# A change to a kernel

A Trainium2 kernel in raw Bass. Each change is traced through the code before it is run; then its result is given, and at the end why.

## The inputs

From the reference program:

~~~python
D_MODEL = 1024
BATCH = 1
SEQ = 1024
DEPTH = 1
DEC_BATCH = 1
DEC_SEQ = 32
PAST_LEN = 128
CHUNK = 64
Q_BLOCK = 128
RMS_EPS = 1e-6
NEG_INF = -1e30
MLA_HEADS = 8
QK_NOPE = 64
QK_ROPE = 32
QK_DIM = QK_NOPE + QK_ROPE
V_DIM = 64
Q_LORA = 256
KV_LORA = 128
ROPE_BASE = 10000.0
ATTN_SCALE = QK_DIM ** -0.5
RWKV_HEADS = 8
RWKV_HEAD = 64
RWKV_DIM = RWKV_HEADS * RWKV_HEAD
W_LORA = 64
A_LORA = 64
G_LORA = 128
LN_X_EPS = 64e-5
N_BRANCH = 2
BRANCH_DIM = 512
MLA_COLS = Q_LORA + KV_LORA + QK_ROPE
RWKV_COLS = 3 * RWKV_DIM + W_LORA + A_LORA + G_LORA
GATE_COLS = N_BRANCH * D_MODEL
IN_COLS = MLA_COLS + RWKV_COLS + GATE_COLS
N_GROUPS = 4
EXPERTS_PER_GROUP = 8
N_EXPERTS = N_GROUPS * EXPERTS_PER_GROUP
EXPERT_FF = 256
TOP_K = 2
MOE_BLOCK = 128
kernel_name = "hybrid_mla_rwkv7_hiermoe_stream_step"
~~~

The reference program's inputs, by name, type and shape:

~~~text
x_prompt: float32 [1, 1024, 1024]
x_sample: float32 [1, 32, 1024]
cache_kv_latent: float32 [1, 1, 128, 128]
cache_k_rope: float32 [1, 1, 128, 32]
state_wkv: float32 [1, 1, 8, 64, 64]
state_shift: float32 [1, 1, 1, 1792]
norm_mix_g: float32 [1, 1024]
w_in: float32 [1, 1024, 4256]
q_norm_g: float32 [1, 256]
w_uq: float32 [1, 256, 8, 96]
kv_norm_g: float32 [1, 128]
w_ukv: float32 [1, 128, 8, 128]
q_head_norm_g: float32 [1, 96]
k_head_norm_g: float32 [1, 96]
rwkv_mu: float32 [1, 1792]
rwkv_w0: float32 [1, 512]
rwkv_w2: float32 [1, 64, 512]
rwkv_a0: float32 [1, 512]
rwkv_a2: float32 [1, 64, 512]
rwkv_g2: float32 [1, 128, 512]
rwkv_k_k: float32 [1, 512]
rwkv_k_a: float32 [1, 512]
rwkv_r_k: float32 [1, 8, 64]
rwkv_lnx_g: float32 [1, 512]
rwkv_lnx_b: float32 [1, 512]
w_out: float32 [1, 2, 512, 1024]
norm_ffn_g: float32 [1, 1024]
w_router_group: float32 [1, 1024, 4]
b_router_group: float32 [1, 4]
w_router_expert: float32 [1, 1024, 4, 8]
b_router_expert: float32 [1, 4, 8]
w_expert_gate: float32 [1, 32, 1024, 256]
w_expert_up: float32 [1, 32, 1024, 256]
w_expert_down: float32 [1, 32, 256, 1024]
~~~

## The kernel

This version passes the check below. Parts that the changes do not touch are left out, as marked.

~~~python
import math
from contextlib import ExitStack
import concourse.bass as bass
from concourse import mybir
F32 = mybir.dt.float32
I32 = mybir.dt.int32
U32 = mybir.dt.uint32
ALU = mybir.AluOpType
ACT = mybir.ActivationFunctionType
AX = mybir.AxisListType.X
P = 128
D = 1024
# ... lines 13 to 18 left out
H, NOPE, ROPE, VD = 8, 64, 32, 64
HALF = ROPE // 2
QK = NOPE + ROPE
QL, KL = 256, 128
MLA = QL + KL + ROPE
# ... lines 24 to 26 left out
ZC = 1792
ZT = ZC // P
# ... lines 29 to 56 left out
def goes_on(eng, sem):
    eng.sem_inc(sem, 1)
# ... lines 59 to 64 left out
def prime(eng, sems):
    for s in sems:
        if not s.name.endswith("_step"):
            eng.sem_inc(s, START)
# ... lines 69 to 73 left out
def mixing_consts(early, io):
    n = early["consts"]
    return ((n["wa2"][:], io["wa2"]), (n["g2"][:], io["g2"]), (n["ident"][:], io["ident"]), (n["vecs"][:], io["vecs"]),
            (n["ln"][:, 0, :], io["rwkv_lnx_g"].partition_broadcast(P)), (n["ln"][:, 1, :], io["rwkv_lnx_b"].partition_broadcast(P)),
            (n["same_head"][:], io["same_head"]), (n["causal"][:], io["causal"]), (n["first"][:], io["first"]),
            (n["merge_mask"][:], io["merge_mask"]), (n["state_given"][:], io["wkv0"]))
def inputs_stage(nc, io, early, held, block):
    HK = H * QK // 2
    with ExitStack() as c:
# ... lines 83 to 96 left out
        g_lat = sb("g_lat", [P, QL + KL])
        g_head = sb("g_head", [P, 2, QK])
        mu = sb("mu", [P, ZT])
        shift_in = sb("shift_in", [P, ZT])
        trigs = sb("trigs", [P, NT + 1, ROPE])
# ... lines 102 to 106 left out
        z = [sb(f"z{j}", [P, ZT, P + 1]) for j in range(2)]
        zlast = sb("zlast", [P, 2, ZT])
        zm = sb("zm", [P, ZT, P])
        p1 = sb("p1", [P, MLA])
        p1sq = sb("p1sq", [P, QL])
        ms = sb("ms", [P, 2])
        cn = sb("cn", [P, QL + KL])
# ... lines 114 to 122 left out
        (w_in, wq_in, wkv_in, shift_consts_in, first_in, past_in, consts_in, ones_set, dve_step, inputs_over,
         x_squared, r_ms, r_root, r_ready, spread_done, h_ready, z_done, z_copied, zm_ready, row_kept,
         p1_done, p1_copied, lat_ss, lat_ms, lat_root, c_ready, cT_done, cT_copied, qkv_done, qkv_copied, head_ms, head_root,
         qk_ready, qkT_done, qkT_copied, lat_stored, v_stored, qk_stored, zm_stored, shift_stored) = (sem(n) for n in (
             "w_in wq_in wkv_in shift_consts_in first_in past_in consts_in ones_set dve_step inputs_over "
             "x_squared r_ms r_root r_ready spread_done h_ready z_done z_copied zm_ready row_kept "
             "p1_done p1_copied lat_ss lat_ms lat_root c_ready cT_done cT_copied qkv_done qkv_copied head_ms head_root "
             "qk_ready qkT_done qkT_copied lat_stored v_stored qk_stored zm_stored shift_stored").split())
        x_in, xT_in, h_stored = ([sem(f"{n}{j}") for j in range(2)] for n in ("x_in", "xT_in", "h_stored"))
        wz_in = [sem(f"wz_in{n}") for n in range(4)]
        GROUPS = [(g, min(4, ZT - g)) for g in range(0, ZT, 4)]
        NG_Z = len(GROUPS)
        PAST_T = -1
        turn = lambda t: t + 1
        heads_of = lambda t: slice(H if t == PAST_T else 0, 2 * H)
        turns_before = lambda t: 0 if t == PAST_T else 2 + 4 * t
        TURNED_BANKS = {PAST_T: ((6, 0), (7, 4)), NT - 1: ((4, 0), (5, 4), (P1_BANK, 8), (C_BANK, 12))}
        turned_banks = lambda t: TURNED_BANKS.get(t, ((4, 0), (5, 4), (6, 8), (7, 12)))
        def store_qk(sp, t):
            sp.wait_ge(qkT_copied, turns_before(t + 1))
            if t != PAST_T:
                sp.dma_start(io["qT_d"][t], qkT[:, 0:H, :]).then_inc(qk_stored, 16)
            sp.dma_start(io["kT_d"][t if t >= 0 else PAST_TILE], qkT[:, H:, :]).then_inc(qk_stored, 16)
        def store_zm(sp, t):
            sp.wait_ge(zm_ready, t + 1)
            sp.dma_start(io["zm_d"][t], zm[:]).then_inc(zm_stored, 16)
        def turn_heads(pe, t):
            pe.wait_ge(qk_ready, turn(t) + 1)
            first = H if t == PAST_T else 0
            for b, h in turned_banks(t):
                for j in range(4):
                    mm = pe.transpose(banks[b][0:QK, j * P:(j + 1) * P], qk[:, first + h + j, :], ident[:])
                mm.then_inc(qkT_done, 1)
        def store_last_row(sp):
            for g in range(2):
                sp.wait_ge(row_kept, g + 1)
                sp.dma_start(io["shift"][g], zlast[:, g, :]).then_inc(shift_stored, 16)
        def all_stored(sp):
            sp.wait_ge(h_stored[0], 16 * ((NT + 1) // 2))
            sp.wait_ge(h_stored[1], 16 * (NT // 2))
            sp.wait_ge(lat_stored, 32 * NT)
            sp.wait_ge(v_stored, 16 * (NT + 1))
            sp.wait_ge(qk_stored, 16 + 32 * NT)
            sp.wait_ge(zm_stored, 16 * NT)
            sp.wait_ge(shift_stored, 32)
            sp.sem_inc(inputs_over, 1)
        last = dict(sems=sems, over=inputs_over, mixed=(zm_ready, NT), z_copied=(z_copied, NG_Z * NT), z_done=(z_done, NG_Z * NT), zm_stored=(zm_stored, 16 * (NT - 1)),
                    kv_copied=(qkv_copied, turn(NT)), turned_copied=(qkT_copied, turns_before(NT)),
                    store_z=lambda sp: store_zm(sp, NT - 1), store_heads=lambda sp: store_qk(sp, NT - 1),
                    store_row=store_last_row, stored=all_stored, turn_heads=lambda pe: turn_heads(pe, NT - 1))
        @block.sync
        def _(sp):
            def load_x(t):
                if t >= 2:
                    sp.wait_ge(x_squared, t - 1)
                sp.dma_start(x[t % 2][:], io["x"][t]).then_inc(x_in[t % 2], 16)
            def load_xT(t):
                if t >= 2:
                    sp.wait_ge(h_ready, t - 1)
                sp.dma_start(xT[t % 2][:], io["xT"][t]).then_inc(xT_in[t % 2], 16)
            def store_h(t):
                sp.wait_ge(h_ready, t + 1)
                sp.dma_start(io["hT_d"][t], hT[t % 2][:]).then_inc(h_stored[t % 2], 16)
            def store_latents(t):
                sp.wait_ge(c_ready, turn(t) + 1)
                sp.dma_start(io["lat"][t], cn[:, QL:]).then_inc(lat_stored, 16)
                sp.dma_start(io["kpe"][t], kpe[:]).then_inc(lat_stored, 16)
            def store_v(t):
                sp.wait_ge(qkv_copied, turn(t) + 1)
                sp.dma_start(io["v_d"][t if t >= 0 else PAST_TILE], v[:]).then_inc(v_stored, 16)
            def load_for_mixing():
                sp.wait_ge(h_stored[0], 16)
                sp.wait_ge(h_stored[1], 16)
                sp.wait_ge(zm_stored, 16)
                for dst, src in mixing_consts(early, io):
                    sp.dma_start(dst, src).then_inc(early["consts_in"], 16)
                sp.dma_start(early["zm"][0], io["zm_d"][0]).then_inc(early["zm_in0"], 16)
                sp.dma_start(early["hT"][0][:], io["hT_d"][0]).then_inc(early["hT_in0"], 16)
                sp.dma_start(early["wg"][0][:], io["w_gates"][:, :, 0:512]).then_inc(early["wg_in0"], 16)
            def load_wz(n):
                g, k = GROUPS[n]
                sp.dma_start(wz[:, :, g * P:(g + k) * P], io["w_z"][:, :, g * P:(g + k) * P]).then_inc(wz_in[n], 16)
            load_x(0)
            sp.dma_start(ident[:], io["ident"]).then_inc(first_in, 16)
            load_xT(0)
            sp.dma_start(g_mix[:], io["norm_mix_g"]).then_inc(first_in, 16)
            sp.dma_start(cn[:, QL:], io["past_lat"]).then_inc(past_in, 16)
# ... lines 210 to 229 stand in the diff
            store_v(PAST_T)
            store_qk(sp, PAST_T)
            for t in range(NT):
                store_latents(t)
                if t + 1 < NT:
                    store_h(t + 1)
                if t + 3 < NT:
                    load_x(t + 3)
                    load_xT(t + 3)
                if t >= 1:
                    store_zm(sp, t - 1)
                store_v(t)
                if t < NT - 1:
                    store_qk(sp, t)
                if t == NT - 3:
                    load_for_mixing()
        @block.gpsimd
        def _(pool):
            pool.memset(z[0][:, :, 0:1], 0.0)
            pool.memset(ones[:], 1.0).then_inc(ones_set, 1)
        @block.vector
        def _(dve):
            step = InOrder(dve, dve_step)
            def root_mean(t):
                dve.wait_ge(x_squared, t + 1)
                dve.tensor_scalar(rs[:, t:t + 1], rs[:, t:t + 1], 1.0 / D, EPS, ALU.mult, ALU.add).then_inc(r_ms, 1)
                dve.wait_ge(r_root, t + 1)
                step(dve.reciprocal(rs[:, t:t + 1], rs[:, t:t + 1]))
                if t >= 1:
                    dve.wait_ge(spread_done, t)
                dve.tensor_scalar(diag[:], ident[:], rs[:, t:t + 1], None, ALU.mult).then_inc(r_ready, 1)
            def normed(t):
                b = t % 2
                dve.wait_ge(xT_in[b], 16 * (t // 2 + 1))
                step(dve.tensor_tensor(xT[b][:], xT[b][:], spread(g_mix[:].unsqueeze(2), [P, DC, P]), ALU.mult))
                dve.wait_ge(spread_done, t + 1)
                if t >= 2:
                    dve.wait_ge(z_done, NG_Z * (t - 1))
                    dve.wait_ge(h_stored[b], 16 * (t // 2))
                dve.tensor_tensor(hT[b][:], xT[b][:], spread(banks[C_BANK][:, 0:P].unsqueeze(1), [P, DC, P]),
                                  ALU.mult).then_inc(h_ready, 1)
            def shifted(t):
                b = t % 2
                zt = z[b]
                cols = P if t < NT - 1 else DEC
                mixed = zm[:, :, 0:cols]
                dve.wait_ge(z_copied, NG_Z * (t + 1))
                if t < NT - 2:
                    dve.tensor_copy(z[1 - b][:, :, 0:1], zt[:, :, P:])
                elif t == NT - 2:
                    dve.tensor_copy(z[1 - b][:, :, 0], shift_in[:])
                if t >= 1:
                    dve.wait_ge(zm_stored, 16 * t)
                step(dve.tensor_tensor(mixed, zt[:, :, 0:cols], zt[:, :, 1:cols + 1], ALU.subtract))
                step(dve.tensor_tensor(mixed, mixed, spread(mu[:].unsqueeze(2), [P, ZT, cols]), ALU.mult))
                if t == NT - 2:
                    dve.tensor_copy(zlast[:, 0, :], zt[:, :, P]).then_inc(row_kept, 1)
                if t == NT - 1:
                    dve.tensor_copy(zlast[:, 1, :], zt[:, :, DEC]).then_inc(row_kept, 1)
                dve.tensor_tensor(mixed, mixed, zt[:, :, 1:cols + 1], ALU.add).then_inc(zm_ready, 1)
            def latent_squares(t):
                dve.wait_ge(lat_ss, 2 * (t + 1))
                step(dve.tensor_scalar(ms[:, 0:1], ms[:, 0:1], 1.0 / QL, EPS, ALU.mult, ALU.add))
                dve.tensor_scalar(ms[:, 1:2], ms[:, 1:2], 1.0 / KL, EPS, ALU.mult, ALU.add).then_inc(lat_ms, 1)
            def latents(t):
                trig = trigs[:, t, :]
                cos, sin = trig[:, 0:HALF], trig[:, HALF:]
                dve.wait_ge(lat_root, t + 1)
                step(dve.reciprocal(ms[:], ms[:]))
                dve.wait_ge(cT_done, turn(t))
                if t >= 1:
                    dve.wait_ge(lat_stored, 32 * t)
                dve.scalar_tensor_tensor(cn[:, 0:QL], p1[:, 0:QL], ms[:, 0:1], g_lat[:, 0:QL], ALU.mult, ALU.mult)
                dve.scalar_tensor_tensor(cn[:, QL:], p1[:, QL:QL + KL], ms[:, 1:2], g_lat[:, QL:], ALU.mult, ALU.mult)
                x1, x2 = p1[:, QL + KL:QL + KL + HALF], p1[:, QL + KL + HALF:]
                for n, (a, b) in enumerate(((x1, cos), (x2, sin), (x1, sin), (x2, cos))):
                    ins = dve.tensor_tensor(rk[:, n, :], a, b, ALU.mult)
                step(ins)
                dve.tensor_tensor(kpe[:, 0:HALF], rk[:, 0, :], rk[:, 1, :], ALU.subtract)
                dve.tensor_tensor(kpe[:, HALF:], rk[:, 2, :], rk[:, 3, :], ALU.add).then_inc(c_ready, 1)
            def heads_normed(t):
                hs = heads_of(t)
                n_heads = 2 * H - hs.start
                dve.wait_ge(qkv_copied, turn(t) + 1)
                dve.wait_ge(c_ready, turn(t) + 1)
                ins = dve.tensor_copy(qk[:, H:, NOPE:], spread(kpe[:].unsqueeze(1), [P, H, ROPE]))
                if t != PAST_T:
                    trig = trigs[:, t, :]
                    cos8, sin8 = (spread(a.unsqueeze(1), [P, H, HALF]) for a in (trig[:, 0:HALF], trig[:, HALF:]))
                    x1, x2 = qk[:, 0:H, NOPE:NOPE + HALF], qk[:, 0:H, NOPE + HALF:]
                    for n, (a, b) in enumerate(((x1, cos8), (x2, sin8), (x1, sin8), (x2, cos8))):
                        ins = dve.tensor_tensor(rt[:, n], a, b, ALU.mult)
                    step(ins)
                    dve.tensor_tensor(x1, rt[:, 0], rt[:, 1], ALU.subtract)
                    ins = dve.tensor_tensor(x2, rt[:, 2], rt[:, 3], ALU.add)
                step(ins)
                step(dve.tensor_tensor(qksq[:, hs], qk[:, hs], qk[:, hs], ALU.mult))
                step(dve.tensor_reduce(hms[:, hs], qksq[:, hs], AX, ALU.add))
                dve.tensor_scalar(hms[:, hs], hms[:, hs], 1.0 / QK, EPS, ALU.mult, ALU.add).then_inc(head_ms, 1)
                dve.wait_ge(head_root, turn(t) + 1)
                step(dve.reciprocal(hms[:, hs], hms[:, hs]))
                step(dve.tensor_tensor(qksq[:, hs], qk[:, hs], spread(hms[:, hs].unsqueeze(2), [P, n_heads, QK]), ALU.mult))
                if t != PAST_T:
# ... lines 333 to 343 stand in the diff
            latent_squares(0)
            root_mean(1)
            for t in range(NT):
                latents(t)
                if t + 1 < NT:
                    normed(t + 1)
                if t == 1:
                    dve.wait_ge(shift_consts_in, 32)
                if t >= 1:
                    shifted(t - 1)
                if t + 2 < NT:
                    root_mean(t + 2)
                heads_normed(t)
                if t + 1 < NT:
                    latent_squares(t + 1)
            shifted(NT - 1)
        @block.scalar
        def _(act):
            def square(t):
                act.wait_ge(x_in[t % 2], 16 * (t // 2 + 1))
                act.activation(x[t % 2][:], x[t % 2][:], ACT.Square, accum_out=rs[:, t:t + 1]).then_inc(x_squared, 1)
            def root(t):
                act.wait_ge(r_ms, t + 1)
                act.activation(rs[:, t:t + 1], rs[:, t:t + 1], ACT.Sqrt).then_inc(r_root, 1)
            def copy_p1(t):
                act.wait_ge(p1_done, t + 1)
                act.wait_ge(c_ready, turn(t))
                act.activation(p1[:], banks[P1_BANK][:, 0:MLA], ACT.Copy).then_inc(p1_copied, 1)
                act.wait_ge(p1_copied, t + 1)
                act.activation(p1sq[:], p1[:, 0:QL], ACT.Square, accum_out=ms[:, 0:1]).then_inc(lat_ss, 1)
                act.wait_ge(lat_ss, 2 * t + 1)
                act.activation(p1sq[:, 0:KL], p1[:, QL:QL + KL], ACT.Square, accum_out=ms[:, 1:2]).then_inc(lat_ss, 1)
            def latent_root(t):
                act.wait_ge(lat_ms, t + 1)
                act.activation(ms[:], ms[:], ACT.Sqrt).then_inc(lat_root, 1)
            def copy_z(t, n):
                g, k = GROUPS[n]
                act.wait_ge(z_done, NG_Z * t + n + 1)
                if t >= 2:
                    act.wait_ge(zm_ready, t - 1)
                act.activation(z[t % 2][:, g:g + k, 1:], banks[Z_BANKS[n % 2]][:, 0:k * P].rearrange("p (a b) -> p a b", a=k),
                               ACT.Copy).then_inc(z_copied, 1)
            def copy_cT(t):
                act.wait_ge(cT_done, turn(t) + 1)
                a = 2 if t == PAST_T else 0
                act.activation(cT[:, a:, :], banks[C_BANK][:, a * P:3 * P].rearrange("p (a b) -> p a b", b=P),
                               ACT.Copy).then_inc(cT_copied, 1)
            def copy_qkv(t):
                act.wait_ge(qkv_done, turn(t) + 1)
                if t != PAST_T:
                    act.wait_ge(qkT_done, turns_before(t))
                    act.wait_ge(v_stored, 16 * turn(t))
                for n in range(2):
                    heads = slice(HB * n, HB * n + HB)
                    if t != PAST_T:
                        act.activation(qk[:, heads, :], banks[Q_BANKS[n]][:, 0:HK], ACT.Copy)
                    kv = banks[KV_BANKS[n]][:].rearrange("p (h d) -> p h d", h=HB)
                    act.activation(qk[:, H + HB * n:H + HB * n + HB, 0:NOPE], kv[:, :, 0:NOPE], ACT.Copy)
                    ins = act.activation(v[:, heads, :], kv[:, :, NOPE:], ACT.Copy)
                ins.then_inc(qkv_copied, 1)
            def head_roots(t):
                act.wait_ge(head_ms, turn(t) + 1)
                hs = heads_of(t)
                act.activation(hms[:, hs], hms[:, hs], ACT.Sqrt).then_inc(head_root, 1)
            def copy_turned(t):
                if t != PAST_T:
                    act.wait_ge(qk_stored, 16 + 32 * t)
                first = H if t == PAST_T else 0
# ... lines 412 to 419 stand in the diff
            copy_p1(0)
            latent_root(0)
            square(1)
            root(1)
            for t in range(NT):
                copy_z(t, 0)
                if t == 0:
                    copy_turned(PAST_T)
                copy_cT(t)
                if t + 2 < NT:
                    square(t + 2)
                    root(t + 2)
                copy_z(t, 1)
                copy_qkv(t)
                copy_z(t, 2)
                head_roots(t)
                copy_z(t, 3)
                if t + 1 < NT:
                    copy_p1(t + 1)
                    latent_root(t + 1)
                copy_turned(t)
        @block.tensor
        def _(pe):
            def spread_root(t):
                pe.wait_ge(r_ready, t + 1)
                if t >= 1:
                    pe.wait_ge(cT_copied, turn(t - 1))
                pe.matmul(banks[C_BANK][:, 0:P], ones[:], diag[:], start=True, stop=True).then_inc(spread_done, 1)
            def project(t):
                pe.wait_ge(h_ready, t + 1)
                if t >= 1:
                    pe.wait_ge(p1_copied, t)
                for k in range(DC):
                    mm = pe.matmul(banks[P1_BANK][:, 0:MLA], hT[t % 2][:, k, :], w[:, k, :], start=(k == 0), stop=(k == DC - 1))
                mm.then_inc(p1_done, 1)
            def project_z(t, n):
                g, k = GROUPS[n]
                if t == 0:
                    pe.wait_ge(wz_in[n], 16)
                if NG_Z * t + n >= 2:
                    pe.wait_ge(z_copied, NG_Z * t + n - 1)
                for j in range(k):
                    for i in range(DC):
                        if t < NT - 1:
                            mm = pe.matmul(banks[Z_BANKS[n % 2]][:, j * P:(j + 1) * P], wz[:, i, (g + j) * P:(g + j + 1) * P],
                                           hT[t % 2][:, i, :], start=(i == 0), stop=(i == DC - 1))
                            continue
                        for q in (slice(0, P // 2), slice(P // 2, P)):
                            mm = pe.matmul(banks[Z_BANKS[n % 2]][q, j * P:j * P + DEC], wz[:, i, (g + j) * P:(g + j + 1) * P][:, q],
                                           hT[t % 2][:, i, 0:DEC], start=(i == 0), stop=(i == DC - 1))
                mm.then_inc(z_done, 1)
            def turn_latents(t):
                pe.wait_ge(c_ready, turn(t) + 1)
                if 0 <= t < NT - 1:
                    pe.wait_ge(h_ready, t + 2)
                for n in range(2 if t == PAST_T else 0, 3):
                    mm = pe.transpose(banks[C_BANK][:, n * P:(n + 1) * P], cn[:, n * P:(n + 1) * P], ident[:])
                mm.then_inc(cT_done, 1)
            def heads(t):
                pe.wait_ge(cT_copied, turn(t) + 1)
                if t != PAST_T:
                    pe.wait_ge(qkT_copied, turns_before(t))
                for n in range(2):
                    if t != PAST_T:
                        for k in range(2):
                            pe.matmul(banks[Q_BANKS[n]][:, 0:HK], cT[:, k, :], wq[:, k, n * HK:(n + 1) * HK],
                                      start=(k == 0), stop=(k == 1))
                    mm = pe.matmul(banks[KV_BANKS[n]][:], cT[:, 2, :], wkv[:, n * 512:(n + 1) * 512], start=True, stop=True)
# ... lines 488 to 496 stand in the diff
            project(0)
            project_z(0, 0)
            turn_heads(pe, PAST_T)
            spread_root(1)
            for t in range(NT):
                if t >= 1:
                    if t + 1 < NT:
                        spread_root(t + 1)
                    project_z(t, 0)
                turn_latents(t)
                project_z(t, 1)
                if t == 0:
                    pe.wait_ge(wq_in, 16)
                heads(t)
                project_z(t, 2)
                project_z(t, 3)
                if t + 1 < NT:
                    project(t + 1)
                    turn_heads(pe, t)
    return last
def mixing(nc, io, early, held, inputs, hand_over, block):
    LEVELS = (2, 4, 8, 16, 32, 64)
    NL = len(LEVELS)
    TURNED = sum(2 * w <= 32 for w in LEVELS)
    UNITS, UW = 4, 512
    ITEMS = UNITS * NT
    LAST = NT - 1
    levels_of = lambda t: NL if t < LAST else sum(w < DEC for w in LEVELS)
    there = lambda t: 0 <= t < NT
    with ExitStack() as c:
        sb = lambda n, s: c.enter_context(nc.sbuf_tensor("b_" + n, s, F32))
        sems = []
        def sem(n):
            sems.append(held.enter_context(nc.semaphore("b_" + n)))
            return sems[-1]
        solve = c.enter_context(nc.psum_tensor("b_solve", [P, 2, 512], F32))
        banks = {i: c.enter_context(nc.psum_tensor(f"b_ps{i}", [P, 512], F32)) for i in range(2, 8)}
        paired = lambda i: banks[i][:].rearrange("p (a b) -> p a b", a=PAIRS)
        XD, WY, C0, C1 = range(2, 6)
        FILLS = (6, 7)
        HALVES = (slice(0, P // 2), slice(P // 2, P))
        HALF_T, Q = P // 2, P // 4
        slot_of = lambda h, g: h if g == 0 else (h + H // 2) % H
        side_of = lambda h, g: g if h < H // 2 else 1 - g
        place_of = lambda h, g: H // 2 * g + h % (H // 2)
        column_of = lambda h: (h + H // 2) % H
        IN_TURN = [h for j in range(H // 2) for h in (j, j + H // 2)]
        BLOCKS_IN_TURN = [(h, g) for j in range(H // 2) for h in (j, j + H // 2) for g in range(2)]
        wa2, g2, ident, vecs, ln, same_head, causal, first, merge_mask, state_given = (early["consts"][n] for n in (
            "wa2 g2 ident vecs ln same_head causal first merge_mask state_given").split())
        w0, a0, k_k, k_a, r_k = (vecs[:, ZT + PAIRS * n:ZT + PAIRS * (n + 1)] for n in range(5))
        wg = [early["wg"][0], sb("wg1", [P, DC, UW])]
        hT = [early["hT"][0], sb("hT1", [P, DC, P])]
        hT_tail = sb("hT_tail", [P, DC, DEC])
        logits = [sb(f"logits{j}", [P, UW]) for j in range(2)]
        zms = early["zm"]
        la = sb("la", [P, P])
        sg = sb("sg", [P, P])
        kk = sb("kk", [P, PAIRS, P])
        kn = sb("kn", [P, PAIRS, P])
        sig = sb("sig", [P, PAIRS, P])
        av = sb("av", [P, PAIRS, P])
        cs = sb("cs", [P, PAIRS, P])
        csm = sig
        one = sb("one", [P, P])
        bias = sb("bias", [P, 2])
        eW = [sb(f"eW{m}", [P, PAIRS, P]) for m in range(3)]
        wc = [sb(f"wc{j}", [P, PAIRS]) for j in range(3)]
        k2 = sb("k2", [P, PAIRS, P])
        art = [sb(f"art{j}", [P, PAIRS, 2 * P]) for j in range(2)]
        bt = sb("bt", [P, PAIRS, P])
        kt = sb("kt", [P, PAIRS, P])
        rkk = kn
        tok = [sb(f"tok{j}", [P, 3, RD]) for j in range(2)]
        bon = [sb(f"bon{j}", [P, H]) for j in range(2)]
        gs = [sb(f"gs{j}", [P, RD]) for j in range(3)]
        M = [sb(f"M{j}", [P, H, 2, 2 * P]) for j in range(2)]
        T = sb("T", [P, H, HALF_T])
        U = [sb(f"U{j}", [P, H, HALF_T]) for j in range(2)]
        U_left = sb("U_left", [P, H, HALF_T])
# ... lines 577 to 600 left out
        consts_in = early["consts_in"]
# ... lines 602 to 699 left out
        def _(pool):
# ... lines 701 to 714 left out
            pool.wait_ge(consts_in, 16 * CONSTS)
# ... lines 716 to 732 left out
        def _(dve):
            step = InOrder(dve, dve_step)
            dve.wait_ge(consts_in, 16 * CONSTS)
# ... lines 736 to 908 left out
        def _(act):
# ... lines 910 to 931 left out
            def decay(n):
# ... lines 933 to 937 left out
                for m, (src, b, sign) in enumerate(((cs, 1, 1.0), (csm, 0, -1.0), (cs, 0, -1.0))):
                    act.activation(eW[m][:], src[:], ACT.Exp, bias=bias[:, b:b + 1], scale=sign * KAPPA).then_inc(e_ready, 1)
# ... lines 940 to 1043 left out
        def _(pe):
# ... lines 1045 to 1213 left out
            pe.wait_ge(consts_in, 16 * CONSTS)
# ... lines 1215 to 1254 left out
def attention(nc, io, keep, early, signals, late, block):
    STEPS = NT
    with ExitStack() as c:
# ... lines 1258 to 1300 left out
        def _(sp):
# ... lines 1302 to 1315 left out
            for dst, src in ((begun["ident"][:], io["ident"]), (begun["wr"][:], io["w_router"]), (begun["br"][:], io["b_router"].partition_broadcast(P)),
                             (begun["before"][:], io["causal"][:, 0:P]), (begun["g_ffn"][:], io["norm_ffn_g"].partition_broadcast(P)),
                             (begun["count_up"][:], io["count_up"].partition_broadcast(P)), (begun["real"][:], io["real"]), (begun["token"][:], io["token"]),
                             (begun["places"][:], io["places"].partition_broadcast(P)), (begun["nobody"][:], io["nobody"]), (begun["fold"][:], io["fold"]), (begun["g_cols"][:], io["g_cols"])):
                sp.dma_start(dst, src).then_inc(keep["begun_in"]["consts"], 16)
# ... lines 1321 to 1374 left out
        def _(act):
            act.sem_inc(score_free, 2)
            act.sem_inc(total_free, 2)
            def exponential(u, p):
# ... lines 1379 to 1387 left out
                act.sem_inc(score_free, 1)
# ... lines 1389 to 1415 left out
        def _(pe):
# ... lines 1417 to 1430 left out
            def turn(u, p):
                b, s = p % 2, tile_of(p)
                wide = len(keys[s]) > 4
                pe.wait_ge(exp_done, ROUND * u + p + 1 + START)
                for n, (_, m) in enumerate(keys[s]):
                    mm = pe.transpose(turned[banks_of(p)[n // 4]][0:m, n % 4 * P:(n % 4 + 1) * P], probs[b][:, n * P:n * P + m], ident[:])
                    if n == 3 and wide:
                        mm.then_inc(turn_done, 1)
                mm.then_inc(turn_done, 1 if wide else 2)
# ... lines 1440 to 1450 left out
            def body(u, ahead):
                for p in range(ROUND):
                    if p + 1 < ROUND + ahead:
                        turn(u, p + 1)
# ... lines 1455 to 1457 left out
            pe.sem_inc(pv_done, 1)
# ... lines 1459 to 1465 left out
            turn(0, 0)
            scores(0, 2)
            rounds(pe, body)
def merge(nc, io, keep, next_ones, block):
    UNITS = 4
    with ExitStack() as c:
# ... lines 1472 to 1475 left out
        wr, br, ident, before, g_ffn, count_up, real, token, places, nobody, fold, g_cols = (begun[n] for n in "wr br ident before g_ffn count_up real token places nobody fold g_cols".split())
# ... lines 1477 to 1514 left out
        consts_in, logits_in[0], x_in[0], o_in[0] = (keep["begun_in"][n] for n in ("consts", "gate", "x", "o"))
# ... lines 1516 to 1605 left out
        def _(dve):
# ... lines 1607 to 1708 left out
            dve.wait_ge(consts_in, 16 * CONSTS)
# ... lines 1710 to 1798 left out
        def _(pe):
            pe.wait_ge(consts_in, 16 * CONSTS)
# ... lines 1801 to 1909 left out
def experts(nc, io, keep, signals, block):
# ... lines 1911 to 1919 left out
    with ExitStack() as c:
# ... lines 1921 to 1970 left out
        def turn(pe, s, n, b, m):
            if s is o:
                pe.wait_ge(s["x_in0"], 16 * (m + 1))
            else:
                pe.wait_ge(s["x_in" + str(b)], 16 * (m + 1))
            pe.wait_ge(s["turn_dve"], n + START)
            pe.wait_ge(s["turn_act"], n + START)
            for k in range(DC):
                mm = pe.transpose(turned[k // 4][:, k % 4 * CAP:(k % 4 + 1) * CAP], xg[b][:, k * P:(k + 1) * P], ident[0:CAP, 0:CAP])
            mm.then_inc(s["turn_done"], 1)
# ... lines 1981 to 2038 left out
        def _(sp):
# ... lines 2040 to 2053 left out
            sp.dma_start(count_up[:], io["count_up"].partition_broadcast(P)).then_inc(const_in, 16)
# ... lines 2055 to 2194 left out
        def _(act):
            copy = lambda dst, src: act.activation(dst, src, ACT.Copy)
# ... lines 2197 to 2214 left out
        def _(pe):
            def work(n):
                turn(pe, o, n, 0, n)
                up(pe, o, n, 0, 0, n, n)
                project(pe, o, n, 0, 0, n)
            turn(pe, s, 0, 0, 0)
            up(pe, s, 0, 0, 0, 0, None)
            turn(pe, s, 1, 1, 0)
            for e in range(NE):
                if e + 1 < NE:
                    up(pe, s, e + 1, (e + 1) % 2, (e + 1) % WB_UP, (e + 1) // WB_UP, e)
                if e + 2 < NE:
                    turn(pe, s, e + 2, (e + 2) % AHEAD, (e + 2) // AHEAD)
                project(pe, s, e, e % 2, e % WB, e // WB)
            overflow(pe, work)
def layer(nc, io):
    with ExitStack() as c:
# ... lines 2232 to 2238 left out
        zm = right(upto_attention, "zm", [P, 2, ZT * P])
        flat = zm[:].rearrange("p a b -> p (a b)")
        view = lambda rows, a, k: flat[0:rows, a:a + k[0] * k[1]].rearrange("p (x y) -> p x y", y=k[1])
        early = dict(
# ... lines 2243 to 2247 left out
            consts={n: right(upto_mixing, n, [P] + s) for n, s in (
                ("wa2", [RD]), ("g2", [RD]), ("ident", [P]), ("vecs", [ZT + 5 * PAIRS]), ("ln", [2, RD]), ("same_head", [P]),
                ("causal", [2 * P]), ("first", [2, P]), ("merge_mask", [5, P // 4]), ("state_given", [PAIRS, P]))},
            **{n: c.enter_context(nc.semaphore("r_" + n)) for n in ("consts_in", "zm_in0", "hT_in0", "wg_in0", "head_in0")},
# ... lines 2252 to 2309 left out
def lay_out(inputs):
# ... lines 2311 to 2321 left out
    trig = np.concatenate([np.cos(ang), np.sin(ang)], axis=1).astype(np.float32).reshape(NT + 1, P, ROPE)
# ... lines 2323 to 2339 left out
    return dict(
        xT=xT, x=x[:NT * P].reshape(NT, P, D), trig=trig, ident=np.eye(P, dtype=np.float32),
        w_mla=chunks(np.ascontiguousarray(w_in[:, :MLA])),
        w_uq=chunks(i["w_uq"][0].reshape(QL, -1)), w_ukv=i["w_ukv"][0].reshape(KL, -1),
        norm_mix_g=np.ascontiguousarray(i["norm_mix_g"][0].reshape(DC, P).T),
        q_norm_g=i["q_norm_g"][0], kv_norm_g=i["kv_norm_g"][0],
        q_head_norm_g=i["q_head_norm_g"][0], k_head_norm_g=i["k_head_norm_g"][0],
        w_z=chunks(np.ascontiguousarray(w_in[:, MLA:MLA + ZC])),
        wa2=np.concatenate([i["rwkv_w2"][0], i["rwkv_a2"][0]], axis=0), g2=i["rwkv_g2"][0],
        vecs=np.ascontiguousarray(np.concatenate([cols(i[n][0]) for n in (
# ... lines 2350 to 2367 left out
        shift0=cols(i["state_shift"][0, 0]), wkv0=wkv0,
        past_lat=i["cache_kv_latent"][0, 0], past_kpe=i["cache_k_rope"][0, 0],
    )
OUTPUTS = dict(out=(NT, P, D), shift=(2, P, ZT), wkv=(2, P, PAIRS, P), lat=(NT, P, KL), kpe=(NT, P, ROPE))
SCRATCH = dict(h2_d=(NT, P, D), oa_d=(NT, P, H, VD), ob_d=(NT, P, H, RH), hT_d=(NT, P, DC, P), gate_d=(NT, P, 4, 512), zm_d=(NT, P, ZT, P), v_d=(NT + 1, P, H, VD), qT_d=(NT + 1, QK, H, P), kT_d=(NT + 1, QK, H, P))
# ... lines 2373 to 2378 left out
    io = {n: nc.dram_tensor(n, a.shape, mybir.dt.from_np(a.dtype), kind="ExternalInput").ap() for n, a in arrays.items()}
    for n, s in OUTPUTS.items():
        io[n] = nc.dram_tensor(n, s, F32, kind="ExternalOutput").ap()
    for n, s in SCRATCH.items():
        io[n] = nc.dram_tensor(n, s, F32, kind="Internal").ap()
# ... lines 2384 to 2397 left out
~~~

## The check

Each version is built for the chip and then run in the instruction-level simulator with its race detector on. The run must end, and the outputs must be finite and agree with the reference within bounds. A version can fail by a data race, a semaphore race, a deadlock, NaN or inf, wrong values, a read of memory that it has not written, or a refusal by the build. The simulator fills memory that was never written with NaN and refuses most reads of bytes that still belong to an earlier tile. The race detector takes semaphore waits and drains, with what follows from them, as order. Queue order serves between TensorE's matmuls and transposes, except in the row-tile case below; on another engine it does not order a compute instruction's write after an earlier compute instruction's read, whatever the distance. It also counts as data races, when nothing orders them, two engines on one PSUM bank and 32-partition quadrant, reads included; two matmuls from different row tiles of one tiling mode into one bank and quadrant; and two Pool instructions in which different Q7 cores both read or both write the same 16 partitions, the cores being counted from each operand's start partition. A wait on an engine's compute instruction covers its earlier compute instructions. Most reads of SBUF or PSUM bytes last written under another tensor's name are refused, padding included.

## Change 1, to the kernel above

~~~diff
--- before.py
+++ after.py
@@ -210,20 +210,12 @@
             sp.dma_start(kpe[:], io["past_kpe"]).then_inc(past_in, 16)
             sp.dma_start(wkv[:], io["w_ukv"]).then_inc(wkv_in, 16)
             sp.dma_start(w[:], io["w_mla"]).then_inc(w_in, 16)
-            for dst, src in ((trigs[:], io["trig"].rearrange("t p n -> p t n")),
-                             (g_head[:, 1, :], io["k_head_norm_g"].partition_broadcast(P)),
-                             (g_head[:, 0, :], io["q_head_norm_g"].partition_broadcast(P)),
-                             (g_lat[:, 0:QL], io["q_norm_g"].partition_broadcast(P)),
-                             (g_lat[:, QL:], io["kv_norm_g"].partition_broadcast(P))):
-                sp.dma_start(dst, src).then_inc(consts_in, 16)
             load_wz(0)
             load_x(1)
             load_xT(1)
             sp.dma_start(wq[:], io["w_uq"]).then_inc(wq_in, 16)
             for n in range(1, NG_Z):
                 load_wz(n)
-            for dst, src in ((mu[:], io["vecs"][:, 0:ZT]), (shift_in[:], io["shift0"])):
-                sp.dma_start(dst, src).then_inc(shift_consts_in, 16)
             store_h(0)
             load_x(2)
             load_xT(2)
@@ -333,11 +325,11 @@
                     dve.tensor_tensor(qk[:, 0:H], qksq[:, 0:H], spread(g_head[:, 0:1], [P, H, QK]), ALU.mult)
                 dve.tensor_tensor(qk[:, H:], qksq[:, H:], spread(g_head[:, 1:2], [P, H, QK]),
                                   ALU.mult).then_inc(qk_ready, 1)
+            dve.wait_ge(past_in, 32)
+            dve.sem_inc(c_ready, 1)
             dve.wait_ge(first_in, 32)
             root_mean(0)
             normed(0)
-            dve.wait_ge(past_in, 32)
-            dve.sem_inc(c_ready, 1)
             dve.wait_ge(consts_in, 16 * 5)
             step(dve.tensor_scalar(g_head[:, 0, :], g_head[:, 0, :], QK ** -0.5, None, ALU.mult))
             heads_normed(PAST_T)
@@ -412,8 +404,16 @@
                 for n, (b, h) in enumerate(turned_banks(t)):
                     act.wait_ge(qkT_done, turns_before(t) + n + 1)
                     act.activation(qkT[:, first + h:first + h + 4, :], banks[b][0:QK, :], ACT.Copy).then_inc(qkT_copied, 1)
+            for dst, src in ((trigs[:], io["trig"].rearrange("t p n -> p t n")),
+                             (g_head[:, 1, :], io["k_head_norm_g"].partition_broadcast(P)),
+                             (g_head[:, 0, :], io["q_head_norm_g"].partition_broadcast(P)),
+                             (g_lat[:, 0:QL], io["q_norm_g"].partition_broadcast(P)),
+                             (g_lat[:, QL:], io["kv_norm_g"].partition_broadcast(P))):
+                act.dma_start(dst, src).then_inc(consts_in, 16)
             square(0)
             root(0)
+            for dst, src in ((mu[:], io["vecs"][:, 0:ZT]), (shift_in[:], io["shift0"])):
+                act.dma_start(dst, src).then_inc(shift_consts_in, 16)
             copy_cT(PAST_T)
             copy_qkv(PAST_T)
             head_roots(PAST_T)
@@ -488,9 +488,9 @@
                 mm.then_inc(qkv_done, 1)
             pe.wait_ge(first_in, 32)
             pe.wait_ge(ones_set, 1)
+            turn_latents(PAST_T)
+            pe.wait_ge(cT_copied, turn(PAST_T) + 1)
             spread_root(0)
-            pe.wait_ge(h_ready, 1)
-            turn_latents(PAST_T)
             pe.wait_ge(wkv_in, 16)
             heads(PAST_T)
             pe.wait_ge(w_in, 16)
~~~

### Trace

1. Hunks in order.
   - SP loses five loads (`trigs`, two of `g_head`, two of `g_lat`, on `consts_in`) and two (`mu`, `shift_in`, on `shift_consts_in`).
   - DVE moves `wait_ge(past_in, 32)` and `sem_inc(c_ready, 1)` ahead of `wait_ge(first_in, 32)`, `root_mean(0)` and `normed(0)`.
   - ACT gains the five loads before `square(0)` and the two after `root(0)`.
   - PE puts `turn_latents(PAST_T)` first, adds `wait_ge(cT_copied, 1)`, then runs `spread_root(0)`; its `wait_ge(h_ready, 1)` goes. PSUM: `C_BANK`.

2. Moved loads: who waits? `consts_in` still totals 5 × 16 = 80, and DVE has `wait_ge(consts_in, 16 * 5)` before its first touch of `g_head`; `trigs` and `g_lat` are first read in `latents(0)`, later on DVE. `shift_consts_in` totals 32, and DVE waits 32 at t = 1, before `shifted(0)` reads `mu`; `shift_in` is read at t = NT - 2. Each semaphore is raised by ACT's DMAs alone and waited at its full total, so no partial count can meet a wait. Sources are external inputs and destinations SBUF, with no cast or transpose. The Trainium skill (DMA: Bandwidth & Descriptors) makes plain DMAs from ACT hardware-generated like SP's. Legal.

3. Can ACT's second pair come too late? It follows `root(0)`, which waits `r_ms` 1. DVE raises that in `root_mean(0)` after `past_in` 32, `first_in` 32 and `x_squared` 1. `past_in` and `first_in` come from SP loads issued with no printed wait ahead; `square(0)` precedes `root(0)` on ACT. The pair is issued. The first five need no wait.

4. Early `c_ready`. DVE increments only after both past loads (`cn[:, QL:]`, `kpe`) reach 32. Who is released at value 1? `turn_latents(PAST_T)` waits turn(-1)+1 = 1; `copy_p1(0)` on ACT waits turn(0) = 1 but first `p1_done` 1; `heads_normed(PAST_T)` comes later on DVE. `store_latents(0)` and `turn_latents(0)` need 2, from `latents(0)`. Does the transpose lack `ident`? PE keeps `wait_ge(first_in, 32)` before it. `cn` is DMA-written, then ordered through DVE's wait and increment. Closed.

5. New PE start: can it lock? PE transposes `cn[:, 256:384]` into `C_BANK` columns 256:384, `cT_done` = 1. It then waits `cT_copied` 1, raised by ACT's `copy_cT(PAST_T)`, behind `square(0)`, `root(0)` and two DMA issues. `root(0)` needs only DVE's `r_ms`, raised before DVE waits on `spread_done`. So ACT passes, `cT_copied` = 1, and PE reaches `spread_root(0)`, waiting `r_ready` 1; DVE gives it after `r_root` 1. Then `spread_done` = 1 lets `normed(0)` raise `h_ready` 1. For t = 0, `root_mean` itself has no `spread_done` wait. SP's `store_h(0)` waits `h_ready` 1 after every load this chain needs. No cycle.

6. `C_BANK` conflicts, the access order being reversed. PE transpose → ACT copy (`cT_done`) → PE matmul (`cT_copied`) → DVE read of columns 0:128 (`spread_done`). Is ACT's read ordered against DVE's? Yes, through `cT_copied`, PE order and `spread_done`. The matmul's `start=True` clears bits of the whole bank, but columns 256:384 are already copied and nothing accumulates on them.

7. The removed `h_ready` wait: can PE now overwrite `C_BANK` under DVE's read in `normed(0)`? After `spread_root(0)` comes `heads(PAST_T)`, writing `KV_BANKS`. Those numbers are left out, but a KV bank equal to `C_BANK` would not fit the eight-bank pattern: the turned heads use 4 to 7, guarded in `heads` by `qkT_copied`, while `P1_BANK` and `C_BANK` are listed apart as late substitutes for 6 and 7. This is an inference. Then `project(0)` has its own `wait_ge(h_ready, 1)`, covering `hT[0]` and everything after. `spread_root(1)` is later still, with `r_ready` 2 and `cT_copied` turn(0) = 1. Closed for printed lines.

8. Other reuse. `latents(0)` rewrites `cn` after `cT_done` 1, so the transpose has read it. `diag` is rewritten in `root_mean(1)` after `spread_done` 1. `cT[:, 2]` is rewritten in `copy_cT(0)` after `cT_done` 2, later on PE than `heads(PAST_T)`. `ones` is covered by the retained `ones_set` wait. `qkv_done` and `copy_qkv(PAST_T)` keep their order on PE and ACT; DVE's `heads_normed(PAST_T)` waits `qkv_copied` 1 after `normed(0)`, which needs only PE's `spread_root(0)`, before `heads`. No lock.

9. No fault found. The riskiest access is `spread_root(0)` writing `C_BANK` after ACT's copy, closed by `pe.wait_ge(cT_copied, turn(PAST_T) + 1)`; DVE's read there is protected by `project(0)`'s `h_ready` wait. The residual risk is the unprinted bank numbers. The forecast is a pass.

Verdict before the run: it passes the check (chance of passing: 93 in 100).

### Result

The version passed the check. It also gave the right result on a Trainium2 chip.

## Why change 1 passed

A near version failed with a semaphore race:

~~~text
SemaphoreRace: Pool (I-10862) drains, which waits for semaphore $121  to reach 80, the software DGE's count for the DMAs it queued on it, but the semaphore is at 0 after being decremented or cleared by Pool (I-3030) without a dma_reset: on hardware Pool is still waiting (dma_reset the semaphore before clearing it).
~~~

From that version to this one:

~~~diff
--- before.py
+++ after.py
@@ -240,12 +240,4 @@
             pool.memset(z[0][:, :, 0:1], 0.0)
             pool.memset(ones[:], 1.0).then_inc(ones_set, 1)
-            for dst, src in ((trigs[:], io["trig"].rearrange("t p n -> p t n")),
-                             (g_head[:, 1, :], io["k_head_norm_g"].partition_broadcast(P)),
-                             (g_head[:, 0, :], io["q_head_norm_g"].partition_broadcast(P)),
-                             (g_lat[:, 0:QL], io["q_norm_g"].partition_broadcast(P)),
-                             (g_lat[:, QL:], io["kv_norm_g"].partition_broadcast(P))):
-                pool.dma_start(dst, src).then_inc(consts_in, 16)
-            for dst, src in ((mu[:], io["vecs"][:, 0:ZT]), (shift_in[:], io["shift0"])):
-                pool.dma_start(dst, src).then_inc(shift_consts_in, 16)
         @block.vector
         def _(dve):
@@ -413,6 +405,14 @@
                     act.wait_ge(qkT_done, turns_before(t) + n + 1)
                     act.activation(qkT[:, first + h:first + h + 4, :], banks[b][0:QK, :], ACT.Copy).then_inc(qkT_copied, 1)
+            for dst, src in ((trigs[:], io["trig"].rearrange("t p n -> p t n")),
+                             (g_head[:, 1, :], io["k_head_norm_g"].partition_broadcast(P)),
+                             (g_head[:, 0, :], io["q_head_norm_g"].partition_broadcast(P)),
+                             (g_lat[:, 0:QL], io["q_norm_g"].partition_broadcast(P)),
+                             (g_lat[:, QL:], io["kv_norm_g"].partition_broadcast(P))):
+                act.dma_start(dst, src).then_inc(consts_in, 16)
             square(0)
             root(0)
+            for dst, src in ((mu[:], io["vecs"][:, 0:ZT]), (shift_in[:], io["shift0"])):
+                act.dma_start(dst, src).then_inc(shift_consts_in, 16)
             copy_cT(PAST_T)
             copy_qkv(PAST_T)
~~~

The place most easily broken is which engine issues the seven moved loads. In the near version Pool issued them: `pool.dma_start(dst, src).then_inc(consts_in, 16)` five times, which makes the 80 of the message, and two more on `shift_consts_in`. So semaphore $121 is likely `consts_in`; the message names only its number. That semaphore was decremented or cleared by Pool (I-3030) without a dma_reset, and a later Pool drain (I-10862) still waited for the software DGE's count of 80, with the semaphore at 0. The rule comes from the message: a semaphore that counts software-DGE DMAs, and whose count a later Pool drain still waits for, is to be dma_reset before it is cleared, as the message puts it. The clearing code is left out.

Here the lines read `act.dma_start(dst, src).then_inc(consts_in, 16)`. The Trainium skill (DMA: Bandwidth & Descriptors) makes DMAs from ACT hardware-generated, so Pool's drain has no software-DGE count on this semaphore. The consumers' wait is unchanged: `dve.wait_ge(consts_in, 16 * 5)`.

The new PE order holds by `pe.wait_ge(cT_copied, turn(PAST_T) + 1)`, which puts ACT's copy out of `C_BANK` before `spread_root(0)` writes there. A version without that wait was not run.

The trace in hindsight. Steps 5 and 6 decided it: the start chain has no cycle, and `C_BANK` accesses are ordered. Step 2 noted that ACT's DMAs are hardware-generated, but only as legality; it did not see that Pool's software queue would fail at the clear. Recounted: 5 × 16 = 80, 2 × 16 = 32, and `turn(PAST_T) + 1` = 1 hold. Step 7 rested on left-out bank numbers, by inference, as it said; the pass settles that for the simulator, and the right result on the chip agrees.

To carry over. When start-up loads move to another engine's queue, check besides the waits whether that queue is Pool's software DGE and whether their semaphore is later cleared without a dma_reset.
